# A change to a kernel

A Trainium2 kernel in Tile. Each change is traced through the code before it is run; then its result is given, and at the end why.

## The inputs

From the reference program:

~~~python
D_MODEL = 1024
BATCH = 1
SEQ = 256
DEPTH = 1
CHUNK = 64
Q_BLOCK = 2 * CHUNK
HEAD_DIM = 64
CONV_CH = 256
CONV_W = 3
SB_HEADS = 6
FOX_HEADS = 6
SB_DIM = SB_HEADS * HEAD_DIM
FOX_DIM = FOX_HEADS * HEAD_DIM
D_MIX = CONV_CH + SB_DIM + FOX_DIM
D_IN = 3 * CONV_CH + 3 * SB_DIM + 3 * FOX_DIM + FOX_HEADS
N_MOD = 6
N_EXPERTS = 32
TOP_K = 4
D_EXPERT = D_MODEL
SWIGLU_ALPHA = 1.702
SWIGLU_LIMIT = 7.0
EPS = 1e-6
kernel_name = 'hybrid_conv_stickbreak_fox_moe_adaln'
_drawn_inputs = setup_inputs
def setup_inputs(seed: int = 0) -> dict:
    key = jax.random.key(seed)
    ks = jax.random.split(key, 24)
    nrm = jax.random.normal
    f32 = jnp.float32
    L, D, E = DEPTH, D_MODEL, N_EXPERTS
    return {
        'x': nrm(ks[0], (BATCH, SEQ, D), f32),
        'c': nrm(ks[1], (BATCH, D), f32),
        'norm1_g': 1.0 + 0.05 * nrm(ks[2], (L, D), f32),
        'w_ada': 0.5 * D ** -0.5 * nrm(ks[3], (L, D, N_MOD * D), f32),
        'b_ada': 0.02 * nrm(ks[4], (L, N_MOD * D), f32),
        'w_in': D ** -0.5 * nrm(ks[5], (L, D, D_IN), f32),
        'conv_w': CONV_W ** -0.5 * nrm(ks[6], (L, CONV_W, CONV_CH), f32),
        'sb_q_g': 1.0 + 0.05 * nrm(ks[7], (L, HEAD_DIM), f32),
        'sb_k_g': 1.0 + 0.05 * nrm(ks[8], (L, HEAD_DIM), f32),
        'fox_q_g': 1.0 + 0.05 * nrm(ks[9], (L, HEAD_DIM), f32),
        'fox_k_g': 1.0 + 0.05 * nrm(ks[10], (L, HEAD_DIM), f32),
        'fox_f_b': 2.0 + 0.5 * nrm(ks[11], (L, FOX_HEADS), f32),
        'out_norm_g': 1.0 + 0.05 * nrm(ks[12], (L, D_MIX), f32),
        'w_out': D_MIX ** -0.5 * nrm(ks[13], (L, D_MIX, D), f32),
        'norm2_g': 1.0 + 0.05 * nrm(ks[14], (L, D), f32),
        'router_w': D ** -0.5 * nrm(ks[15], (L, D, E), f32),
        'router_b': 0.01 * nrm(ks[16], (L, E), f32),
        'w_mlp1': D ** -0.5 * nrm(ks[17], (L, E, D, 2 * D_EXPERT), f32),
        'b_mlp1': 0.01 * nrm(ks[18], (L, E, 2 * D_EXPERT), f32),
        'w_mlp2': D_EXPERT ** -0.5 * nrm(ks[19], (L, E, D_EXPERT, D), f32),
        'b_mlp2': 0.01 * nrm(ks[20], (L, E, D), f32),
    }
def setup_inputs(seed=0):
    import zlib
    import numpy as np
    out = dict(_drawn_inputs(seed))
    spreads = {}
    factors = {'sb_q_g': 5.896,
     'sb_k_g': 6.644,
     'fox_q_g': 6.262,
     'fox_k_g': 5.046,
     'router_b': 3.484,
     'b_mlp1': 28.214,
     'b_mlp2': 34.867}
    for name, (base, spread) in spreads.items():
        noise = np.random.default_rng([zlib.crc32(name.encode()), seed]).standard_normal(out[name].shape)
        drawn = base * np.exp(spread * noise) if base else spread * noise
        out[name] = __import__('jax').numpy.asarray(drawn.astype(out[name].dtype))
    for name, factor in factors.items():
        out[name] = (out[name] * factor).astype(out[name].dtype)
    return out
~~~

## The kernel

This version passes the check below. Parts that the changes do not touch are left out, as marked.

~~~python
import itertools
from contextlib import ExitStack, nullcontext
import concourse.bass as bass
import concourse.tile as tile
from concourse import mybir
from concourse.masks import make_identity
from concourse._compat import with_exitstack
F32 = mybir.dt.float32
F32R = mybir.dt.float32r
BF16 = mybir.dt.bfloat16
I32 = mybir.dt.int32
U32 = mybir.dt.uint32
AF = mybir.ActivationFunctionType
ALU = mybir.AluOpType
AX = mybir.AxisListType
PSUM = bass.MemoryType.PSUM
P = 128
D = 1024
KD = D // P
S = 256
NT = S // P
NE = 32
TOPK = 4
HD = 64
EPS = 1e-6
BIG = -1.0e30
CH = 2048
KINDS = {"l": 6, "h": 8, "x": 2, "c": 3}
RING = "lllccchhhhhhxhhlllx"
CAP = 64
MORE = ((64, 32), (96, 64), (160, 64), (224, 32))
C_C, C_N1, C_N2, C_ON, C_CW, C_G = 0, 8, 16, 24, 32, 38
C_FB, C_RB, C_BC = 42, 48, 80
NP1 = 128
NB = 3 * D
def bcast(ap, n):
    return ap.rearrange("p (a o) -> p a o", o=1).to_broadcast([ap.shape[0], ap.shape[1], n])
@with_exitstack
def trunk(ctx: ExitStack, tc: tile.TileContext, x_d, p1_d, p2_d, be_d, ada_d, win_d, wout_d, w1_d, w2_d, out_d):
    nc = tc.nc
    const = ctx.enter_context(tc.tile_pool(name="const", bufs=1))
    ring = ctx.enter_context(tc.tile_pool(name="ring", bufs=2))
    tmp = ctx.enter_context(tc.tile_pool(name="tmp", bufs=2))
    sm = ctx.enter_context(tc.tile_pool(name="sm", bufs=2))
    psA = ctx.enter_context(tc.tile_pool(name="psA", bufs=2, space=PSUM))
    psB = ctx.enter_context(tc.tile_pool(name="psB", bufs=2, space=PSUM))
    def big(kind, name):
        return ring.tile([P, CH], F32, tag=kind, bufs=KINDS[kind], name=name)
    def t4(name):
        return tmp.tile([P, 1536], F32, tag="t4", bufs=1, name=name)
    def t2k(name, dtype=F32):
        return tmp.tile([P, 512], dtype, tag="t2", name=name)
    def t4o(name):
        return tmp.tile([P, 1024], F32, tag="o", bufs=1, name=name)
    def t1k(name, tag="aT"):
        return sm.tile([P, 256], F32, tag=tag, name=name)
    def pa(name):
        return psA.tile([P, 2, 512], F32, tag="A", name=name)
    def pj(name):
        return psB.tile([P, 512], F32, tag="J", name=name)
    def pb(name):
        return psB.tile([P, 512], F32, tag="B", name=name)
    last = []
    def mm(out, lhsT, rhs, start, stop):
        last[:] = [nc.tensor.matmul(out, lhsT, rhs, start=start, stop=stop, skip_group_check=True).ins]
    def turn(out, in_):
        last[:] = [nc.tensor.transpose(out, in_, ident).ins]
    def queue(*stages):
        for stage in stages:
            with tc.issue_after(last[0]) if last else nullcontext():
                stage()
    def mm3(out, lhsT, rhs, start, stop):
        for i, j in ((0, 0), (0, 1), (1, 0)):
            mm(out, lhsT[i].bitcast(F32R), rhs[j].bitcast(F32R), start and i + j == 0, stop and i == 1)
    def load(src, name, p=P, kind="l"):
        t = big(kind, name)[0:p, 0:src.shape[1]]
        nc.sync.dma_start(t, src)
        return t
    def split(t, name):
        hi, lo = big("h", f"{name}h"), big("h", f"{name}l")
        for i in range(2):
            cs = slice(i * CH // 2, (i + 1) * CH // 2)
            nc.scalar.copy(hi[:, cs].bitcast(F32R), t[:, cs])
            nc.vector.tensor_tensor(lo[:, cs].bitcast(F32R), t[:, cs], hi[:, cs], op=ALU.subtract)
        return hi, lo
    def view(pair, pattern, **kw):
        return tuple(t.rearrange(pattern, **kw) for t in pair)
    nc.scalar.preload_act_table_set("natural_log_exp_and_others")
    p1 = sm.tile([P, NP1], F32, tag="ox", name="p1")
    nc.scalar.dma_start(p1, p1_d)
    xr = const.tile([P, NT, D], F32, name="xr")
    nc.sync.dma_start(xr, x_d.rearrange("(t p) d -> p t d", p=P))
    fw, ba, rw = (t1k(*n) for n in (("fw", "sc"), ("ba",), ("rw",)))
    ident = const.tile([P, P], F32, name="ident")
    make_identity(nc, ident)
    ident3 = const.tile([3 * NE, NE], BF16, name="ident3")
# ... lines 97 to 99 left out
    one = const.tile([P, 1], F32, name="one")
# ... lines 101 to 103 left out
    ONGT = masks[:, 5:7, :]
    NSB = masks[:, 7:10, :]
    NFX = masks[:, 10:13, :]
# ... lines 107 to 110 left out
    def keep(out, src, fill, sign, op):
        nc.gpsimd.affine_select(out=out, in_=src, compare_op=op, fill=fill, base=0,
                                pattern=[[-sign, P]], channel_multiplier=sign)
    LE = sm.tile([P, P], F32, tag="ox", name="LE")
# ... lines 115 to 118 left out
    GT = ONGT[:, 1, :]
# ... lines 120 to 126 left out
    SEL = const.tile([P, 1], F32, name="SEL")
# ... lines 128 to 130 left out
    SELE = const.tile([P, NE], F32, name="SELE")
# ... lines 132 to 135 left out
    slots = const.tile([P, CAP + 32], F32, name="slots")
    iote = const.tile([P, NE], F32, name="iote")
    for t, base in ((slots, 1), (iote, 0)):
# ... lines 139 to 142 left out
    epsc = const.tile([P, 1], F32, name="epsc")
    nc.vector.memset(epsc, EPS)
    def rsqrt_mean(out, in_, n):
        nc.scalar.activation(out, in_, AF.Ln, scale=1.0 / n, bias=epsc)
        nc.scalar.activation(out, out, AF.Exp, scale=-0.5)
# ... lines 148 to 154 left out
    for name in order.split():
# ... lines 156 to 160 left out
        else:
            tiles, src = {"a": (ada, ada_d), "w": (win, win_d), "o": (wout, wout_d)}[kind]
            tiles[c] = load(src[c], name)
    parts = {}
    silu = const.tile([P, KD], F32, name="silu")
    nc.scalar.activation(silu, p1[:, C_C:C_C + KD], AF.Exp, scale=-1.0)
    nc.vector.tensor_scalar(silu, silu, 1.0, None, op0=ALU.add)
    nc.vector.reciprocal(silu, silu)
    nc.vector.tensor_mul(silu, silu, p1[:, C_C:C_C + KD])
    def ada_pe(c, ps):
        w = ada[c].rearrange("p (k n) -> p k n", k=KD)
        for h in range(2):
            for j in range(4):
                k = 2 * j + h
                mm(ps[32 * j:32 * j + 32, :], silu[:, k:k + 1].to_broadcast([P, 32]), w[:, k, :], h == 0, h == 1)
    def ada_dve(c, part):
        w = ada[c].rearrange("p (k n) -> p k n", k=KD)
        nc.vector.tensor_scalar(part, w[:, 0], silu[:, 0:1], None, op0=ALU.mult)
        for k in range(1, KD):
            nc.vector.scalar_tensor_tensor(part, w[:, k], silu[:, k:k + 1], part, op0=ALU.mult, op1=ALU.add)
    def ada_cols(m, c, cols, gain, ps, parts, add):
        for i, part in enumerate(parts):
            for j in range(2):
                mm(ps[:, 2 * i + j:2 * i + j + 1], part[:, j * P:(j + 1) * P], add, True, True)
        cs = slice(2 * c, 2 * c + 2)
        bias = p1[:, C_BC + 8 * m:C_BC + 8 * m + 16].rearrange("p (m k) -> p m k", m=2)
        nc.vector.tensor_tensor(cols[:, :, cs], ps.rearrange("p (m k) -> p m k", m=2), bias[:, :, cs], op=ALU.add)
        nc.vector.scalar_tensor_tensor(cols[:, 1, cs], cols[:, 1, cs], 1.0, p1[:, gain + 2 * c:gain + 2 * c + 2],
                                       op0=ALU.add, op1=ALU.mult)
    xn2 = const.tile([P, NT, D], F32, name="xn2")
    scratch = itertools.cycle((xn2[:, 0, :], xn2[:, 1, :]))
    for t in range(NT):
        ss = sm.tile([P, 1], F32, tag="ss", name=f"n1ss{t}")
        nc.scalar.activation(t4(f"n1j{t}")[:, 0:D], xr[:, t, :], AF.Square, accum_out=ss)
        rsqrt_mean(ss, ss, D)
        nc.vector.tensor_scalar(xn[:, t, :], xr[:, t, :], ss, None, op0=ALU.mult)
    ts1 = const.tile([P, 2, KD], F32, name="ts1")
    t1, s1 = ts1[:, 0, :], ts1[:, 1, :]
    turned1 = {}
    def turn1(c):
        turned1[c] = pb(f"hTps{c}").rearrange("p (k s) -> p k s", k=2)
        for i in range(2):
            for t in range(NT):
                k = 2 * c + i
                turn(turned1[c][:, i, t * P:(t + 1) * P], xn[:, t, k * P:(k + 1) * P])
    def ada1(c):
        parts[c] = pa(f"adaps{c}"), t2k(f"part{c}").rearrange("p (m n) -> p m n", m=2)
        ps, part = parts[c]
        for m in range(2):
            ada_pe(4 * m + c, ps[:, m, 0:256])
        nc.scalar.copy(part, ps[:, :, 0:256])
    def modulated1(c):
        ps, part = parts.pop(c)
        ada_cols(0, c, ts1, C_N1, ps[:, 0, 256:260], (part[:, 0, :], part[:, 1, :]), SEL)
        for i in range(2):
            k = 2 * c + i
            tr = turned1[c][:, i, :]
            nc.vector.tensor_scalar(hT[:, k, :], tr, s1[:, k:k + 1], t1[:, k:k + 1], op0=ALU.mult, op1=ALU.add)
            nc.scalar.copy(hT2[0][:, k, :].bitcast(F32R), hT[:, k, :])
            nc.vector.tensor_tensor(hT2[1][:, k, :].bitcast(F32R), hT[:, k, :], hT2[0][:, k, :], op=ALU.subtract)
    gains = const.tile([P, 4], F32, name="gains")
    nc.vector.tensor_copy(gains, p1[:, C_G:C_G + 4])
    for j in (0, 2):
        nc.vector.tensor_scalar(gains[:, j:j + 1], p1[:, C_G + j:C_G + j + 1], HD ** -0.5, None, op0=ALU.mult)
    class Proj:
        def __init__(self, c, ps=None):
            self.c, self.ps = c, pj(f"pr{c}") if ps is None else ps
            self.w = view(split(win[c], f"win{c}"), "p (k n) -> p k n", k=KD)
            self.k = 0
        def steps(self, n=KD):
            a, b = (hT2, self.w) if 6 <= self.c <= 8 else (self.w, hT2)
            for k in range(self.k, self.k + n):
                for j in range(2):
                    mm3(self.ps[:, j * S:(j + 1) * S], [x[:, k, j * P:(j + 1) * P] for x in a], [x[:, k, :] for x in b],
                        k == 0 and j == 0, k == KD - 1)
            self.k += n
            return self.ps
    def proj(c):
        return Proj(c).steps()
    def v_cols(ps, c):
        at = (c - 6) * S
        nc.scalar.copy(v[:, :, at:at + S], ps.rearrange("p (t n) -> p t n", t=NT))
    def qk_norm(ps, i):
        sq = t2k(f"qksq{i}")
        nc.scalar.activation(sq, ps, AF.Square)
        ps2 = pb(f"qkss{i}")
        mm(ps2, BD, sq, True, True)
        rsqrt_mean(sq, ps2, HD)
        mixer, pair = i // 3, i % 3
        for j in range(2):
            nc.vector.scalar_tensor_tensor(qk[mixer][:, 2 * pair + j, :], ps[:, j * S:(j + 1) * S],
                                           gains[:, 2 * mixer + j:2 * mixer + j + 1],
                                           sq[:, j * S:(j + 1) * S], op0=ALU.mult, op1=ALU.mult)
    def two(t):
        return t[:, 0:768].rearrange("p (h s) -> p h s", h=2), t[:, 1024:1792].rearrange("p (h s) -> p h s", h=2)
    def sb_scores(pair):
        q, k = qk[0][:, 2 * pair, :], qk[0][:, 2 * pair + 1, :]
        ps = pa(f"sb{pair}")
# ... lines 259 to 268 left out
        nc.scalar.activation(e, e, AF.Exp, scale=-1.0)
        nc.scalar.activation(e, e, AF.Ln, bias=1.0)
# ... lines 271 to 275 left out
    def sb_weights(ps, e, r):
        for j in range(2):
            mm(ps[:, j, 0:384], NGE, r[:, j, :], False, False)
            mm(ps[:, j, P:S], nones, r[:, j, 256:384], False, True)
        for j in range(2):
            nc.vector.tensor_tensor(e[:, j, :], ps[:, j, 0:384], NSB.rearrange("p b s -> p (b s)"), op=ALU.add)
        nc.scalar.activation(e, e, AF.Exp)
        return e
    def values(w, chunk):
        ps = pb(f"pv{chunk}")
        head = 2 * (chunk - 2)
        for t in range(NT):
            for j in range(2):
                o = ps[64 * j:64 * j + 64, 0:256] if t == 0 else ps[64 * j:64 * j + 64, P:S]
                rhs = w[:, j, 0:256] if t == 0 else w[:, j, 256:384]
                mm(o, v[:, t, (head + j) * HD:(head + j + 1) * HD], rhs, t == 0, t == 1)
        sq = next(scratch)
        nc.scalar.copy(sq[:, 512:512 + S], ps[:, 0:S])
        nc.scalar.activation(sq[:, 0:S], sq[:, 512:512 + S], AF.Square)
        return sq
    def head_norm(sq, chunk):
        ps = pb(f"hnps{chunk}")
        mm(ps[:, 0:S], BD, sq[:, 0:S], True, True)
        rsqrt_mean(sq[:, 256:256 + S], ps[:, 0:S], HD)
        nc.vector.scalar_tensor_tensor(yT[:, chunk, :], sq[:, 512:512 + S], p1[:, C_ON + chunk:C_ON + chunk + 1],
                                       sq[:, 256:256 + S], op0=ALU.mult, op1=ALU.mult)
    logf = const.tile([P, NT, 6], F32, name="logf")
    def forget_gate():
        ps = pb("flog")
# ... lines 305 to 308 left out
        part = sm.tile([P, 256], F32, tag="part", name="flogp")
        nc.scalar.copy(part, ps[:, :S])
        ps = pb("flogt")
        for t in range(NT):
            mm(ps[:, 8 * t:8 * t + 6], part[:, t * P:(t + 1) * P], SEL6, True, True)
        f = sm.tile([P, NT, 6], F32, tag="f", name="f")
        g = sm.tile([P, NT, 6], F32, tag="f", name="g")
# ... lines 316 to 319 left out
        nc.scalar.activation(g, g, AF.Exp, scale=-1.0)
        nc.scalar.activation(g, g, AF.Ln, bias=1.0)
        nc.vector.scalar_tensor_tensor(logf, f, 0.0, g, op0=ALU.min, op1=ALU.subtract)
    def fox_scores(pair):
# ... lines 324 to 330 left out
        ps = pa(f"fx{pair}")
# ... lines 332 to 343 left out
        st = sm.tile([P, 2, 3, 2], F32, tag="st", name=f"st{pair}")
        for j in range(2):
# ... lines 346 to 349 left out
            for b, cols in ((0, slice(0, P)), (1, slice(P, 384))):
                nc.scalar.activation(w[:, j, cols], w[:, j, cols], AF.Exp, bias=st[:, j, 0, b:b + 1],
                                     accum_out=st[:, j, 1, b:b + 1])
            nc.vector.reciprocal(st[:, j, 2, :], st[:, j, 1, :])
            for b, cols in ((0, slice(0, P)), (1, slice(P, 384))):
                nc.vector.tensor_scalar(w[:, j, cols], w[:, j, cols], st[:, j, 2, b:b + 1], None, op0=ALU.mult)
        return tt, w
    def fox_weights(tt, w, pair):
        ps = pa(f"fxT{pair}")
        wT = tt[:, 0:768].rearrange("p (h s) -> p h s", h=2)
        for j in range(2):
            for b in range(3):
                turn(ps[:, j, b * P:(b + 1) * P], w[:, j, b * P:(b + 1) * P])
        nc.scalar.copy(wT, ps[:, :, 0:384])
        return wT
    def conv_taps(ps, b):
        tt = next(scratch)
        nc.scalar.copy(tt[:, 0:S], ps[:, 0:S])
        vp = tt[:, 256:256 + S + 2]
        nc.vector.memset(vp[:, 0:2], 0.0)
        nc.vector.tensor_mul(vp[:, 2:], tt[:, 0:S], ps[:, S:2 * S])
        cw = p1[:, C_CW + 3 * b:C_CW + 3 * b + 3]
        y = sm.tile([P, S], F32, tag="part", name=f"cy{b}")
        nc.vector.tensor_scalar(y, vp[:, 0:S], cw[:, 0:1], None, op0=ALU.mult)
        nc.vector.scalar_tensor_tensor(y, vp[:, 1:S + 1], cw[:, 1:2], y, op0=ALU.mult, op1=ALU.add)
        nc.vector.scalar_tensor_tensor(y, vp[:, 2:S + 2], cw[:, 2:3], y, op0=ALU.mult, op1=ALU.add)
        return y
    def conv_out(ps, y, b):
        sq = next(scratch)
        nc.vector.tensor_mul(sq[:, 512:512 + S], y, ps[:, b * S:(b + 1) * S])
        nc.scalar.activation(sq[:, 0:S], sq[:, 512:512 + S], AF.Square)
        return sq
    g1 = sm.tile([P, D], F32, tag="xg", bufs=1, name="g1")
    g2 = const.tile([P, 512], F32, name="g2")
    g2q = const.tile([P, 256], F32, name="g2q")
    ts2 = const.tile([P, 2, KD], F32, name="ts2")
    t2, s2 = ts2[:, 0, :], ts2[:, 1, :]
    def rows(m, c):
        ps = pb(f"adaps{m}{c}")[:, 0:256]
        ada_pe(4 * m + c, ps)
        if m == 5 and c == 0:
            parts[m] = t4("part5")
        parts[m, c] = parts[m][:, 256 * c:256 * c + 256] if m == 5 else sm.tile([P, 256], F32, tag="part", name=f"part{m}{c}")
        nc.scalar.copy(parts[m, c], ps)
    def gate_row(m, c):
        ps = pb(f"row{m}{c}")[:, 0:256]
        row = c if m == 2 else 4 + c
        mm(ps, SEL.to_broadcast([P, P]), parts.pop((m, c)), True, False)
        mm(ps, ident[:, row:row + 1].to_broadcast([P, P]), ba, False, True)
        if m == 2:
            nc.scalar.copy(g1[:, 256 * c:256 * c + 256], ps)
        else:
            r = slice(0, 64) if c < 2 else slice(64, 128)
            nc.scalar.copy(g2[r, 256 * (c % 2):256 * (c % 2) + 256], ps[r, :])
            nc.scalar.copy(g2q[32 * c:32 * c + 32, :], ps[32 * c:32 * c + 32, :])
    def cols2(m, c):
        parts[m, c] = xn2[:, m - 3, 768:D] if c % 2 else t1k(f"part{m}{c}", "partp")
        ada_dve(4 * m + c, parts[m, c])
    def mod2(c):
        ada_cols(3, c, ts2, C_N2, pb(f"ac2{c}")[:, 0:4], [parts.pop((m, c)) for m in (3, 4)], one)
    ops = {}
    def out_proj(t, ks, first=False, last=False, ns=(0, 1)):
        if t not in ops:
            ops[t] = pa(f"op{t}")
        ps = ops[t]
        for i, k in enumerate(ks):
            for n in ns:
                mm(ps[:, n, :], yT[:, k, t * P:(t + 1) * P], wout[k // 2][:, k % 2 * D + n * 512:k % 2 * D + (n + 1) * 512],
                   first and i == 0, last and i == len(ks) - 1)
    be = const.tile([3 * NE, NB], BF16, name="be")
    def biases(i):
        r = raw[i]
        cs = slice(2 * D * i, 2 * D * i + r.shape[1])
        nc.scalar.copy(be[:, cs], r)
        for p in (2 * NE, NE):
            nc.vector.tensor_tensor(r[0:p], r[0:p], be[0:p, cs], op=ALU.subtract)
            nc.scalar.copy(be[0:p, cs], r[0:p])
    two_ps = pa("pr17")
    early = {}
    def begin(c, ps=None):
        early[c] = Proj(c, ps)
    def steps(c, n=KD):
        early[c].steps(n - early[c].k)
# ... lines 433 to 529 left out
    cols2(4, 3)
    out_proj(0, (2, 3), first=True)
    head_norm(d5, 7)
    head_norm(d6, 0)
    rows(5, 3)
    d7 = conv_out(a11, y1, 1)
    out_proj(0, (4, 5))
    head_norm(d7, 1)
    mod2(3)
    out_proj(0, (6, 7, 0, 1), last=True)
    lg = const.tile([P, NT, NE], F32, name="lg")
    top = const.tile([P, NT, 8], F32, name="top")
    idx = const.tile([P, NT, 8], U32, name="idx")
    idf = const.tile([P, NT, 8], F32, name="idf")
    tw = const.tile([P, NT, 8], F32, name="tw")
    rs = const.tile([P, NT, 3], F32, name="rs")
    mask = const.tile([P, NT, NE], F32, name="mask")
    gate = const.tile([P, NT, NE], F32, name="gate")
    ss2 = const.tile([P, NT, 2], F32, name="ss2")
    def residual(t, n):
        cs = slice(512 * n, 512 * n + 512)
        y = t2k(f"n2j{t}{n}")
        nc.vector.tensor_mul(y, ops[t][:, n, :], g1[:, cs])
        nc.vector.tensor_add(xr[:, t, cs], xr[:, t, cs], y)
        nc.scalar.activation(y, xr[:, t, cs], AF.Square, accum_out=ss2[:, t, n:n + 1])
    rstd2 = const.tile([P, NT], F32, name="rstd2")
    def norm2(t):
        r = rstd2[:, t:t + 1]
        nc.vector.tensor_add(r, ss2[:, t, 0:1], ss2[:, t, 1:2])
        rsqrt_mean(r, r, D)
        nc.scalar.activation(xn2[:, t, 0:512], xr[:, t, 0:512], AF.Copy, scale=r)
        nc.vector.tensor_scalar(xn2[:, t, 512:D], xr[:, t, 512:D], r, None, op0=ALU.mult)
    h2T = {}
    def turned2(t):
        h2T[t] = (sm.tile([P, D], F32, tag="xg", bufs=1, name="h2T") if t else t4o("h2T0")).rearrange("p (k s) -> p k s", k=KD)
        for b in range(2):
            ps = pb(f"h2ps{t}{b}")
            for i in range(4):
                k = 4 * b + i
                turn(ps[:, i * P:(i + 1) * P], xr[:, t, k * P:(k + 1) * P])
            o = h2T[t][:, 4 * b:4 * b + 4, :]
            ps = ps.rearrange("p (k s) -> p k s", k=4)
            if b:
                nc.vector.tensor_copy(o, ps)
            else:
                nc.scalar.copy(o, ps)
    logits = {}
    def logit(t):
        ps = pb(f"lg{t}")
        for h in range(2):
            for j in range(4):
                k = 4 * h + j
                mm(ps[32 * j:32 * j + 32, 0:P], rw[:, NE * k:NE * (k + 1)], h2T[t][:, k, :], h == 0, h == 1)
        part = sm.tile([P, 256], F32, tag="part", name=f"lgp{t}")
        nc.scalar.copy(part[:, 0:P], ps[:, 0:P])
        logits[t] = part
    def route(t):
        ps = pb(f"lgt{t}")
        mm(ps[:, 0:NE], logits[t][:, 0:P], SELE, True, True)
        nc.vector.scalar_tensor_tensor(lg[:, t, :], ps[:, 0:NE], rstd2[:, t:t + 1], rc, op0=ALU.mult, op1=ALU.add)
        nc.vector.max(top[:, t, :], lg[:, t, :])
        nc.vector.max_index(idx[:, t, :], top[:, t, :], lg[:, t, :])
        nc.vector.tensor_copy(idf[:, t, :], idx[:, t, :])
        for i in range(TOPK):
            which = idf[:, t, i:i + 1]
            if i == 0:
                nc.vector.tensor_scalar(mask[:, t, :], iote, which, None, op0=ALU.is_equal)
            else:
                nc.vector.scalar_tensor_tensor(mask[:, t, :], iote, which, mask[:, t, :], op0=ALU.is_equal, op1=ALU.add)
    def gates(t):
        nc.vector.tensor_scalar(rs[:, t, 0:1], top[:, t, 0:1], -1.0, None, op0=ALU.mult)
        nc.scalar.activation(tw[:, t, 0:TOPK], top[:, t, 0:TOPK], AF.Exp, bias=rs[:, t, 0:1],
                             accum_out=rs[:, t, 1:2])
        nc.vector.reciprocal(rs[:, t, 2:3], rs[:, t, 1:2])
        nc.vector.tensor_scalar(tw[:, t, 0:TOPK], tw[:, t, 0:TOPK], rs[:, t, 2:3], None, op0=ALU.mult)
        for i in range(TOPK):
            which = idf[:, t, i:i + 1]
            w = tw[:, t, i:i + 1]
            if i == 0:
                nc.vector.tensor_scalar(gate[:, t, :], iote, which, w, op0=ALU.is_equal, op1=ALU.mult)
            else:
                gi = sm.tile([P, NE], F32, tag="gi", name=f"gi{t}{i}")
                nc.vector.tensor_scalar(gi, iote, which, w, op0=ALU.is_equal, op1=ALU.mult)
                nc.vector.tensor_add(gate[:, t, :], gate[:, t, :], gi)
    rc = const.tile([P, NE], F32, name="rc")
    ps = pb("rc")
    for k in range(KD):
        mm(ps[:, 0:NE], t2[:, k:k + 1].to_broadcast([P, P]), rw[:, NE * k:NE * (k + 1)], k == 0, k == KD - 1)
    nc.vector.tensor_tensor(rc, ps[:, 0:NE], p1[:, C_RB:C_RB + NE], op=ALU.add)
    rwk = rw.rearrange("p (k n) -> p k n", k=KD)
    nc.vector.tensor_tensor(rwk, rwk, bcast(s2, NE), op=ALU.mult)
    for n in range(2):
        residual(0, n)
    pos = const.tile([P, NT, NE], F32, name="pos")
    def place(t):
        ps = pb(f"pos{t}")[:, 0:NE]
        if t:
            mm(ps, one.to_broadcast([P, P]), mask[:, 0, :], True, False)
        mm(ps, LE, mask[:, t, :], t == 0, True)
        nc.vector.tensor_tensor(pos[:, t, :], ps, mask[:, t, :], op=ALU.mult)
    def onehot(oh, base, m, es, pos):
        at = slots[:, base:base + m].rearrange("p (o c) -> p o c", o=1).to_broadcast([P, len(es), m])
        nc.vector.tensor_tensor(oh, at, bcast(pos[:, es[0]:es[0] + len(es)], m), op=ALU.is_equal)
    def gather(ps, oh, t, w):
        for k in range(KD):
            mm(ps[:, k * w:(k + 1) * w], xn2[:, t, k * P:(k + 1) * P], oh.rearrange("p e c -> p (e c)"),
               t == 0 and k * w % 512 == 0, t == NT - 1)
    def modulated2(xg, ps, w):
        for k in range(KD):
            o = xg[:, k].rearrange("p e c -> p (e c)")
            if k % 2:
                nc.vector.tensor_scalar(o, ps[:, k * w:(k + 1) * w], s2[:, k:k + 1], t2[:, k:k + 1],
                                        op0=ALU.mult, op1=ALU.add)
            else:
                nc.scalar.activation(o, ps[:, k * w:(k + 1) * w], AF.Identity, scale=s2[:, k:k + 1], bias=t2[:, k:k + 1])
    def slots_first(sc, og, name):
        ps = pb(f"og{name}")
        for t in range(NT):
            turn(ps[:, t * P:(t + 1) * P], og[:, t].rearrange("p e c -> p (e c)"))
        nc.scalar.copy(sc, ps[:, 0:S])
    ready = {}
    class Prepare:
        def __init__(self, e):
            self.e = e
            self.oh = sm.tile([P, NT, 2, CAP], F32, tag="part", name=f"oh{e}")
            self.ps = pa(f"xg{e}").rearrange("p b m -> p (b m)")
        def half(self, t):
            onehot(self.oh[:, t], 0, CAP, [self.e, self.e + 1], pos[:, t])
            gather(self.ps, self.oh[:, t], t, 2 * CAP)
        def rest(self):
            e = self.e
            xg = sm.tile([P, KD, 2, CAP], F32, tag="xg", bufs=1, name=f"xg{e}")
            modulated2(xg, self.ps, 2 * CAP)
            og = sm.tile([P, NT, 2, CAP], F32, tag="part", name=f"og{e}")
            ox = sm.tile([P, NT, 2, 32], F32, tag="ox", name=f"ox{e}")
            sc = sm.tile([P, S], F32, tag="sc", name=f"sc{e}")
            for t in range(NT):
                if e == 0:
                    gates(t)
                onehot(ox[:, t], CAP, 32, [e, e + 1], pos[:, t])
                nc.vector.tensor_tensor(og[:, t], self.oh[:, t], bcast(gate[:, t, e:e + 2], CAP), op=ALU.mult)
            slots_first(sc, og, e)
            for i in range(2):
                ready[e + i] = xg[:, :, i, :], sc, ox[:, :, i, :]
    def prepare(e):
        p = Prepare(e)
        for t in range(NT):
            p.half(t)
        p.rest()
    out_proj(1, range(KD), True, True, (0,))
    turned2(0)
    norm2(0)
    residual(1, 0)
    out_proj(1, range(0, 4), True, False, (1,))
    logit(0)
    route(0)
    out_proj(1, range(4, KD), False, True, (1,))
    residual(1, 1)
    p0 = Prepare(0)
    queue(lambda: place(0), lambda: gate_row(5, 0), lambda: turned2(1), lambda: norm2(1), lambda: logit(1), lambda: route(1), lambda: p0.half(0), lambda: gate_row(5, 1), lambda: place(1), lambda: gate_row(5, 2), lambda: p0.half(1), lambda: gate_row(5, 3))
    ps = pb("cnt")
    for t in range(NT):
        mm(ps[0:1, 0:NE], one, mask[:, t, :], t == 0, t == NT - 1)
    cnt = const.tile([1, NE], I32, name="cnt")
    p0.rest()
    nc.vector.tensor_copy(cnt, ps[0:1, 0:NE])
    w1s, w2s = {}, {}
    todo = [(e, i) for e in range(NE) for i in range(12)]
    def prefetch(n):
        for _ in range(min(n, len(todo))):
            e, i = todo.pop(0)
            t = big(RING[(12 * e + i) % len(RING)], f"we{e}_{i}")
            nc.sync.dma_start(t, w1_d[e, i] if i < 8 else w2_d[e, i - 8])
            (w1s if i < 8 else w2s).setdefault(e, []).append(t)
    prefetch(len(RING))
    def inner(x, m):
        c = P // m // 2
        return x.rearrange("p (h s c n) -> p h c s n", h=2, s=2, c=c), c
    def first(u, e, G, xg, m, name, a=None):
        n = 512 * m // P
        jobs = [(ident3[:, e:e + 1].to_broadcast([3 * NE, m]), be[:, G * D:(G + 1) * D])]
        for k in range(KD):
            jobs.append((xg[:, k], w1s[e][4 * G + k // 2][:, k % 2 * D:(k % 2 + 1) * D]))
        for i, (lhsT, w) in enumerate(jobs):
            w, c = inner(w, m)
            for q in range(P // m):
                mm(u[m * q:m * q + m, 0:2 * n].rearrange("p (s n) -> p s n", s=2), lhsT, w[:, q // c, q % c],
                   i == 0, i == KD)
        t = t2k(f"sw{name}")
        gl, sg = t[:, 0:n], t[:, n:2 * n]
        if a is None:
            a = t1k(f"a{name}", "partp")
        ln = a[:, 0:n]
        nc.vector.tensor_scalar(gl, u[:, 0:n], 7.0, None, op0=ALU.min)
        nc.scalar.activation(sg, gl, AF.Sigmoid, scale=1.702)
        nc.vector.tensor_scalar(ln, u[:, n:2 * n], 7.0, -7.0, op0=ALU.min, op1=ALU.max)
        nc.vector.scalar_tensor_tensor(ln, ln, 1.0, gl, op0=ALU.add, op1=ALU.mult)
        nc.vector.tensor_mul(ln, ln, sg)
        return ln
    def turned(ln, m, aT, name):
        n = 512 * m // P
        ps = pb(f"aT{name}")
        for j in range(n // P):
            turn(ps[:, j * P:(j + 1) * P], ln[:, j * P:(j + 1) * P])
        nc.scalar.copy(aT.rearrange("p j s -> p (j s)"), ps[:, 0:n])
    def second(ps, e, G, aT, m):
        n = D * m // P
        jobs = [] if G else [(ident3[:, e:e + 1].to_broadcast([3 * NE, m]), be[:, 2 * D:3 * D])]
        k = 4 * G
        for q in range(P // m):
            for j in range(n // 2 // P):
                jobs.append((aT[:, j, m * q:m * q + m], w2s[e][k // 2][:, k % 2 * D:(k % 2 + 1) * D]))
                k += 1
        for i, (lhsT, w) in enumerate(jobs):
            for q in range(P // m):
                mm(ps[m * q:m * q + m, 0:n], lhsT, w[:, q * n:(q + 1) * n], G == 0 and i == 0, G == 1 and i == len(jobs) - 1)
    def scatter(o, sc, name):
        for t in range(NT):
            y = pa(f"y{name}_{t}")
            for h in range(2):
                mm(y[:, h, :], sc[:, t * P:(t + 1) * P], o[:, h * 512:h * 512 + 512], True, True)
            nc.vector.tensor_add(xr[:, t, :], xr[:, t, :], y.rearrange("p h m -> p (h m)"))
    def gather32(xg, oh, name):
        ps = pb(f"xg{name}")[:, 0:256]
        for t in range(NT):
            x = xn2[:, t, :].rearrange("p (k q i) -> p q k i", k=KD, q=4)
            for q in range(4):
                mm(ps[32 * q:32 * q + 32, :].rearrange("p (k i) -> p k i", k=KD), oh[:, t], x[:, q], t == 0, t == 1)
        nc.vector.transpose(xg.rearrange("p k c -> p (k c)"), ps)
        nc.vector.tensor_tensor(xg, xg, bcast(s2, 32), op=ALU.mult)
        nc.vector.tensor_tensor(xg, xg, bcast(t2, 32), op=ALU.add)
    def more(e, base, m):
        name = f"{e}_{base}"
        n, c = D * m // P, P // m
        ov = t4(f"ov{name}")
        a, sc = ov[:, 0:256], ov[:, 256:512]
        xg = ov[:, 512:512 + KD * m].rearrange("p (k c) -> p k c", k=KD)
        aT = ov[:, 1024:1024 + KD * m].rearrange("p (g j s) -> p g j s", g=2, s=P)
        og = ov[:, 1024:1280].rearrange("p (t e c) -> p t e c", t=NT, e=c)
        if base == CAP:
            oh = ready[e][2]
        else:
            oh = ov[:, 0:NT * m].rearrange("p (t e c) -> p t e c", t=NT, e=1)
            past = sm.tile([P, NT, 1], F32, tag="past", bufs=1, name=f"past{name}")
            nc.vector.tensor_scalar(past, pos[:, :, e:e + 1], float(base), None, op0=ALU.subtract)
            for t in range(NT):
                onehot(oh[:, t], 0, m, [0], past[:, t])
            oh = oh[:, :, 0, :]
        if m == 32:
            gather32(xg, oh, name)
        else:
            ps = pa(f"xg{name}").rearrange("p b m -> p (b m)")
            for t in range(NT):
                gather(ps, oh[:, t].rearrange("p (e c) -> p e c", e=1), t, m)
            modulated2(xg.rearrange("p k (e c) -> p k e c", e=1), ps, m)
        for t in range(NT):
            nc.vector.tensor_scalar(og[:, t], oh[:, t:t + 1, :].to_broadcast([P, c, m]), gate[:, t, e:e + 1], None, op0=ALU.mult)
        slots_first(sc, og, name)
        us = pa(f"u{name}")
        for G in range(2):
            turned(first(us[:, G, :], e, G, xg, m, f"{name}_{G}", a), m, aT[:, G], f"{name}_{G}")
        ps = pa(f"o{name}")[:, 0, :]
        for G in range(2):
            second(ps, e, G, aT[:, G], m)
        o = ov[:, 512:512 + n]
        nc.vector.tensor_mul(o, ps[:, 0:n], g2 if c == 2 else g2q)
        for t in range(NT):
            for i in range(c // 2):
                y = pa(f"y{name}_{t}{i}")
                for h in range(2):
                    r = slice(m * (2 * i + h), m * (2 * i + h) + m)
                    mm(y[:, h, 0:n], sc[r, t * P:(t + 1) * P], o[r, :], True, True)
                x = xr[:, t, 2 * i * n:2 * (i + 1) * n].rearrange("p (h n) -> p h n", h=2)
                nc.vector.tensor_add(x, x, y[:, :, 0:n])
    def if_more(n_e, e, blocks=MORE):
        with tc.If(n_e > blocks[0][0]):
            more(e, *blocks[0])
            if blocks[1:]:
                if_more(n_e, e, blocks[1:])
    late = None
    for e in range(NE):
        if e:
            prefetch(4)
        xg, sc, _ = ready[e]
        aT = [t1k(f"aT{e}_{G}").rearrange("p (j s) -> p j s", j=2) for G in range(2)]
        with tc.issue_after(last[0]) if e else nullcontext():
            a = first(pj(f"u{e}_0"), e, 0, xg, CAP, f"{e}_0")
        if late:
            scatter(*late)
        turned(a, CAP, aT[0], f"{e}_0")
        a = first(pj(f"u{e}_1"), e, 1, xg, CAP, f"{e}_1")
        if e % 2 and e + 1 < NE:
            prepare(e + 1)
        ps = pj(f"o{e}")
        if e:
            second(ps, e, 0, aT[0], CAP)
        n_e = nc.values_load(cnt[0:1, e:e + 1], min_val=0, max_val=S)
        if_more(n_e, e)
        if e == 0:
            second(ps, e, 0, aT[0], CAP)
        prefetch(8)
        turned(a, CAP, aT[1], f"{e}_1")
        second(ps, e, 1, aT[1], CAP)
        if e % 2 == 0:
            o = t4o(f"o{e}")
        for h in range(2):
            r = slice(64 * h, 64 * h + 64)
            nc.vector.tensor_mul(o[64 * (e % 2):64 * (e % 2) + 64, 512 * h:512 * h + 512], ps[r, :], g2[r, :])
        late = (o, sc, str(e)) if e % 2 else None
        del w1s[e], w2s[e]
    o, sc, _ = late
    ys = [pa(f"y{t}") for t in range(NT)]
    for h in range(2):
        cs = slice(512 * h, 512 * h + 512)
        for t in range(NT):
            mm(ys[t][:, h, :], sc[:, t * P:(t + 1) * P], o[:, cs], True, True)
            nc.vector.tensor_add(xr[:, t, cs], xr[:, t, cs], ys[t][:, h, :])
            (nc.sync, nc.scalar)[t].dma_start(out_d[t * P:(t + 1) * P, cs], xr[:, t, cs])
def _layout(inp):
    import numpy as np
    f = {k: np.asarray(v) for k, v in inp.items()}
    def cols(v, n=P):
        return v.reshape(-1, n).T
    def rows(v, n):
        return np.broadcast_to(v.reshape(1, -1), (P, n))
    def pad(v):
        return np.concatenate([v, np.zeros((P - v.shape[0], v.shape[1]), np.float32)], 0)
    w_in = f["w_in"][0]
    twice = lambda v: np.concatenate([v, v]).reshape(P, 1)
# ... lines 859 to 868 left out
    be = np.concatenate([np.concatenate([b1, f["b_mlp2"][0]], axis=1)] * 3)
# ... lines 870 to 880 left out
    win = np.concatenate([w_in[:, a:a + n] for a, n in pick], axis=1)
    def blocks(w, n):
        return w.reshape(KD, P, -1, n).transpose(2, 1, 0, 3).reshape(-1, P, KD * n)
    return {
# ... lines 885 to 890 left out
def kernel(**inputs):
    import numpy as np
    import concourse.bacc as bacc
    from concourse.bass_utils import run_bass_kernel_spmd
    arrays = {f"in_{k}": np.ascontiguousarray(v) for k, v in _layout(inputs).items()}
    nc = bacc.Bacc("TRN2", target_bir_lowering=False, num_devices=1)
    args = [nc.dram_tensor(k, v.shape, mybir.dt.from_np(v.dtype), kind="ExternalInput").ap() for k, v in arrays.items()]
    args.append(nc.dram_tensor("out", (S, D), F32, kind="ExternalOutput").ap())
    with tile.TileContext(nc) as tc:
        trunk(tc, *args)
    r = run_bass_kernel_spmd(nc, [arrays], core_ids=[0])
    return r.results[0]["out"].reshape(1, S, D)
~~~

## The check

Each version is built for the chip and then run in the instruction-level simulator with its race detector on. The run must end, and the outputs must be finite and agree with the reference within bounds. A version can fail by a data race, a semaphore race, a deadlock, NaN or inf, wrong values, a read of memory that it has not written, or a refusal by the build. The simulator fills memory that was never written with NaN and refuses most reads of bytes that still belong to an earlier tile. Tile gives a tile its slot at its first write; tiles of one tag take their slots in the order in which the code first writes them, while other ready work may be reordered; a deadlock over slots is found when the kernel is built.

## Change 1, to the kernel above

~~~diff
--- before.py
+++ after.py
@@ -25,8 +25,8 @@
 EPS = 1e-6
 BIG = -1.0e30
 CH = 2048
-KINDS = {"l": 6, "h": 8, "x": 2, "c": 3}
-RING = "lllccchhhhhhxhhlllx"
+KINDS = {"l": 7, "h": 8, "x": 2, "c": 3}
+RING = "llllccchhhhhhxhhlllx"
 CAP = 64
 MORE = ((64, 32), (96, 64), (160, 64), (224, 32))
 C_C, C_N1, C_N2, C_ON, C_CW, C_G = 0, 8, 16, 24, 32, 38
@@ -46,8 +46,6 @@
     psB = ctx.enter_context(tc.tile_pool(name="psB", bufs=2, space=PSUM))
     def big(kind, name):
         return ring.tile([P, CH], F32, tag=kind, bufs=KINDS[kind], name=name)
-    def t4(name):
-        return tmp.tile([P, 1536], F32, tag="t4", bufs=1, name=name)
     def t2k(name, dtype=F32):
         return tmp.tile([P, 512], dtype, tag="t2", name=name)
     def t4o(name):
@@ -191,7 +189,7 @@
     scratch = itertools.cycle((xn2[:, 0, :], xn2[:, 1, :]))
     for t in range(NT):
         ss = sm.tile([P, 1], F32, tag="ss", name=f"n1ss{t}")
-        nc.scalar.activation(t4(f"n1j{t}")[:, 0:D], xr[:, t, :], AF.Square, accum_out=ss)
+        nc.scalar.activation(xn2[:, t, :], xr[:, t, :], AF.Square, accum_out=ss)
         rsqrt_mean(ss, ss, D)
         nc.vector.tensor_scalar(xn[:, t, :], xr[:, t, :], ss, None, op0=ALU.mult)
     ts1 = const.tile([P, 2, KD], F32, name="ts1")
@@ -381,15 +379,12 @@
         return sq
     g1 = sm.tile([P, D], F32, tag="xg", bufs=1, name="g1")
     g2 = const.tile([P, 512], F32, name="g2")
-    g2q = const.tile([P, 256], F32, name="g2q")
     ts2 = const.tile([P, 2, KD], F32, name="ts2")
     t2, s2 = ts2[:, 0, :], ts2[:, 1, :]
     def rows(m, c):
         ps = pb(f"adaps{m}{c}")[:, 0:256]
         ada_pe(4 * m + c, ps)
-        if m == 5 and c == 0:
-            parts[m] = t4("part5")
-        parts[m, c] = parts[m][:, 256 * c:256 * c + 256] if m == 5 else sm.tile([P, 256], F32, tag="part", name=f"part{m}{c}")
+        parts[m, c] = t1k(f"part{m}{c}", "part" if m == 2 else "sc" if c < 2 else "partp")
         nc.scalar.copy(parts[m, c], ps)
     def gate_row(m, c):
         ps = pb(f"row{m}{c}")[:, 0:256]
@@ -401,7 +396,6 @@
         else:
             r = slice(0, 64) if c < 2 else slice(64, 128)
             nc.scalar.copy(g2[r, 256 * (c % 2):256 * (c % 2) + 256], ps[r, :])
-            nc.scalar.copy(g2q[32 * c:32 * c + 32, :], ps[32 * c:32 * c + 32, :])
     def cols2(m, c):
         parts[m, c] = xn2[:, m - 3, 768:D] if c % 2 else t1k(f"part{m}{c}", "partp")
         ada_dve(4 * m + c, parts[m, c])
@@ -537,13 +531,6 @@
     head_norm(d7, 1)
     mod2(3)
     out_proj(0, (6, 7, 0, 1), last=True)
-    lg = const.tile([P, NT, NE], F32, name="lg")
-    top = const.tile([P, NT, 8], F32, name="top")
-    idx = const.tile([P, NT, 8], U32, name="idx")
-    idf = const.tile([P, NT, 8], F32, name="idf")
-    tw = const.tile([P, NT, 8], F32, name="tw")
-    rs = const.tile([P, NT, 3], F32, name="rs")
-    mask = const.tile([P, NT, NE], F32, name="mask")
     gate = const.tile([P, NT, NE], F32, name="gate")
     ss2 = const.tile([P, NT, 2], F32, name="ss2")
     def residual(t, n):
@@ -574,6 +561,14 @@
             else:
                 nc.scalar.copy(o, ps)
     logits = {}
+    lg, mask, gi, top, idx, idf, tw, rs = [], [], [], [], [], [], [], []
+    def router_tiles():
+        all_ = t4o("router")
+        at = 0
+        for out, n in ((lg, NE), (mask, NE), (gi, NE), (top, 8), (idx, 8), (idf, 8), (tw, 8), (rs, 3)):
+            for t in range(NT):
+                out.append(all_[:, at:at + n])
+                at += n
     def logit(t):
         ps = pb(f"lg{t}")
         for h in range(2):
@@ -586,31 +581,30 @@
     def route(t):
         ps = pb(f"lgt{t}")
         mm(ps[:, 0:NE], logits[t][:, 0:P], SELE, True, True)
-        nc.vector.scalar_tensor_tensor(lg[:, t, :], ps[:, 0:NE], rstd2[:, t:t + 1], rc, op0=ALU.mult, op1=ALU.add)
-        nc.vector.max(top[:, t, :], lg[:, t, :])
-        nc.vector.max_index(idx[:, t, :], top[:, t, :], lg[:, t, :])
-        nc.vector.tensor_copy(idf[:, t, :], idx[:, t, :])
+        nc.vector.scalar_tensor_tensor(lg[t], ps[:, 0:NE], rstd2[:, t:t + 1], rc, op0=ALU.mult, op1=ALU.add)
+        nc.vector.max(top[t], lg[t])
+        nc.vector.max_index(idx[t].bitcast(U32), top[t], lg[t])
+        nc.vector.tensor_copy(idf[t], idx[t].bitcast(U32))
         for i in range(TOPK):
-            which = idf[:, t, i:i + 1]
+            which = idf[t][:, i:i + 1]
             if i == 0:
-                nc.vector.tensor_scalar(mask[:, t, :], iote, which, None, op0=ALU.is_equal)
+                nc.vector.tensor_scalar(mask[t], iote, which, None, op0=ALU.is_equal)
             else:
-                nc.vector.scalar_tensor_tensor(mask[:, t, :], iote, which, mask[:, t, :], op0=ALU.is_equal, op1=ALU.add)
+                nc.vector.scalar_tensor_tensor(mask[t], iote, which, mask[t], op0=ALU.is_equal, op1=ALU.add)
     def gates(t):
-        nc.vector.tensor_scalar(rs[:, t, 0:1], top[:, t, 0:1], -1.0, None, op0=ALU.mult)
-        nc.scalar.activation(tw[:, t, 0:TOPK], top[:, t, 0:TOPK], AF.Exp, bias=rs[:, t, 0:1],
-                             accum_out=rs[:, t, 1:2])
-        nc.vector.reciprocal(rs[:, t, 2:3], rs[:, t, 1:2])
-        nc.vector.tensor_scalar(tw[:, t, 0:TOPK], tw[:, t, 0:TOPK], rs[:, t, 2:3], None, op0=ALU.mult)
+        nc.vector.tensor_scalar(rs[t][:, 0:1], top[t][:, 0:1], -1.0, None, op0=ALU.mult)
+        nc.scalar.activation(tw[t][:, 0:TOPK], top[t][:, 0:TOPK], AF.Exp, bias=rs[t][:, 0:1],
+                             accum_out=rs[t][:, 1:2])
+        nc.vector.reciprocal(rs[t][:, 2:3], rs[t][:, 1:2])
+        nc.vector.tensor_scalar(tw[t][:, 0:TOPK], tw[t][:, 0:TOPK], rs[t][:, 2:3], None, op0=ALU.mult)
         for i in range(TOPK):
-            which = idf[:, t, i:i + 1]
-            w = tw[:, t, i:i + 1]
+            which = idf[t][:, i:i + 1]
+            w = tw[t][:, i:i + 1]
             if i == 0:
                 nc.vector.tensor_scalar(gate[:, t, :], iote, which, w, op0=ALU.is_equal, op1=ALU.mult)
             else:
-                gi = sm.tile([P, NE], F32, tag="gi", name=f"gi{t}{i}")
-                nc.vector.tensor_scalar(gi, iote, which, w, op0=ALU.is_equal, op1=ALU.mult)
-                nc.vector.tensor_add(gate[:, t, :], gate[:, t, :], gi)
+                nc.vector.tensor_scalar(gi[t], iote, which, w, op0=ALU.is_equal, op1=ALU.mult)
+                nc.vector.tensor_add(gate[:, t, :], gate[:, t, :], gi[t])
     rc = const.tile([P, NE], F32, name="rc")
     ps = pb("rc")
     for k in range(KD):
@@ -624,9 +618,9 @@
     def place(t):
         ps = pb(f"pos{t}")[:, 0:NE]
         if t:
-            mm(ps, one.to_broadcast([P, P]), mask[:, 0, :], True, False)
-        mm(ps, LE, mask[:, t, :], t == 0, True)
-        nc.vector.tensor_tensor(pos[:, t, :], ps, mask[:, t, :], op=ALU.mult)
+            mm(ps, one.to_broadcast([P, P]), mask[0], True, False)
+        mm(ps, LE, mask[t], t == 0, True)
+        nc.vector.tensor_tensor(pos[:, t, :], ps, mask[t], op=ALU.mult)
     def onehot(oh, base, m, es, pos):
         at = slots[:, base:base + m].rearrange("p (o c) -> p o c", o=1).to_broadcast([P, len(es), m])
         nc.vector.tensor_tensor(oh, at, bcast(pos[:, es[0]:es[0] + len(es)], m), op=ALU.is_equal)
@@ -682,6 +676,7 @@
     residual(1, 0)
     out_proj(1, range(0, 4), True, False, (1,))
     logit(0)
+    router_tiles()
     route(0)
     out_proj(1, range(4, KD), False, True, (1,))
     residual(1, 1)
@@ -689,7 +684,7 @@
     queue(lambda: place(0), lambda: gate_row(5, 0), lambda: turned2(1), lambda: norm2(1), lambda: logit(1), lambda: route(1), lambda: p0.half(0), lambda: gate_row(5, 1), lambda: place(1), lambda: gate_row(5, 2), lambda: p0.half(1), lambda: gate_row(5, 3))
     ps = pb("cnt")
     for t in range(NT):
-        mm(ps[0:1, 0:NE], one, mask[:, t, :], t == 0, t == NT - 1)
+        mm(ps[0:1, 0:NE], one, mask[t], t == 0, t == NT - 1)
     cnt = const.tile([1, NE], I32, name="cnt")
     p0.rest()
     nc.vector.tensor_copy(cnt, ps[0:1, 0:NE])
@@ -758,18 +753,17 @@
         nc.vector.transpose(xg.rearrange("p k c -> p (k c)"), ps)
         nc.vector.tensor_tensor(xg, xg, bcast(s2, 32), op=ALU.mult)
         nc.vector.tensor_tensor(xg, xg, bcast(t2, 32), op=ALU.add)
-    def more(e, base, m):
+    def more(e, aT, base, m):
         name = f"{e}_{base}"
         n, c = D * m // P, P // m
-        ov = t4(f"ov{name}")
-        a, sc = ov[:, 0:256], ov[:, 256:512]
-        xg = ov[:, 512:512 + KD * m].rearrange("p (k c) -> p k c", k=KD)
-        aT = ov[:, 1024:1024 + KD * m].rearrange("p (g j s) -> p g j s", g=2, s=P)
-        og = ov[:, 1024:1280].rearrange("p (t e c) -> p t e c", t=NT, e=c)
+        xg = t2k(f"xg{name}")[:, 0:KD * m].rearrange("p (k c) -> p k c", k=KD)
+        og, sc = (t1k(f"{x}{name}", "part") for x in ("og", "sc"))
+        og = og.rearrange("p (t e c) -> p t e c", t=NT, e=c)
+        a = t1k(f"a{name}", "partp")
         if base == CAP:
             oh = ready[e][2]
         else:
-            oh = ov[:, 0:NT * m].rearrange("p (t e c) -> p t e c", t=NT, e=1)
+            oh = a[:, 0:NT * m].rearrange("p (t e c) -> p t e c", t=NT, e=1)
             past = sm.tile([P, NT, 1], F32, tag="past", bufs=1, name=f"past{name}")
             nc.vector.tensor_scalar(past, pos[:, :, e:e + 1], float(base), None, op0=ALU.subtract)
             for t in range(NT):
@@ -786,13 +780,29 @@
             nc.vector.tensor_scalar(og[:, t], oh[:, t:t + 1, :].to_broadcast([P, c, m]), gate[:, t, e:e + 1], None, op0=ALU.mult)
         slots_first(sc, og, name)
         us = pa(f"u{name}")
-        for G in range(2):
-            turned(first(us[:, G, :], e, G, xg, m, f"{name}_{G}", a), m, aT[:, G], f"{name}_{G}")
         ps = pa(f"o{name}")[:, 0, :]
-        for G in range(2):
-            second(ps, e, G, aT[:, G], m)
-        o = ov[:, 512:512 + n]
-        nc.vector.tensor_mul(o, ps[:, 0:n], g2 if c == 2 else g2q)
+        half = [slice(n // 2 * G % 256, n // 2 * G % 256 + n // 2) for G in range(2)]
+        def inner_columns(G):
+            first(us[:, G, :], e, G, xg, m, f"{name}_{G}", a[:, half[G]])
+        def result(G):
+            x = aT[:, half[G]].rearrange("p (j s) -> p j s", s=P)
+            turned(a[:, half[G]], m, x, f"{name}_{G}")
+            second(ps, e, G, x, m)
+        inner_columns(0)
+        if m == 32:
+            inner_columns(1)
+            result(0)
+        else:
+            result(0)
+            inner_columns(1)
+        result(1)
+        o = t2k(f"o{name}")[:, 0:n]
+        if c == 2:
+            nc.vector.tensor_mul(o, ps[:, 0:n], g2)
+        else:
+            for q in range(c):
+                r = slice(m * q, m * q + m)
+                nc.vector.tensor_mul(o[r, :], ps[r, 0:n], g2[r, q % 2 * n:q % 2 * n + n])
         for t in range(NT):
             for i in range(c // 2):
                 y = pa(f"y{name}_{t}{i}")
@@ -801,11 +811,11 @@
                     mm(y[:, h, 0:n], sc[r, t * P:(t + 1) * P], o[r, :], True, True)
                 x = xr[:, t, 2 * i * n:2 * (i + 1) * n].rearrange("p (h n) -> p h n", h=2)
                 nc.vector.tensor_add(x, x, y[:, :, 0:n])
-    def if_more(n_e, e, blocks=MORE):
+    def if_more(n_e, e, aT, blocks=MORE):
         with tc.If(n_e > blocks[0][0]):
-            more(e, *blocks[0])
+            more(e, aT, *blocks[0])
             if blocks[1:]:
-                if_more(n_e, e, blocks[1:])
+                if_more(n_e, e, aT, blocks[1:])
     late = None
     for e in range(NE):
         if e:
@@ -824,7 +834,7 @@
         if e:
             second(ps, e, 0, aT[0], CAP)
         n_e = nc.values_load(cnt[0:1, e:e + 1], min_val=0, max_val=S)
-        if_more(n_e, e)
+        if_more(n_e, e, t1k(f"aT{e}"))
         if e == 0:
             second(ps, e, 0, aT[0], CAP)
         prefetch(8)
~~~

### Trace

1. The hunks, in order.
- `KINDS["l"]` goes from 6 to 7 and `RING` from 19 to 20 letters.
- `t4` (tag "t4", 6144 bytes) goes; the norm-1 square lands in `xn2[:, t, :]`.
- `g2q` goes. `rows` puts its row-5 parts in tags "sc" (c = 0, 1) and "partp" (c = 2, 3).
- Seven const router tiles and tag "gi" go. Slices of one `t4o("router")` (tag "o", one slot) replace them in `route`, `gates`, `place` and the count.
- `more` takes its buffers from "t2", "part", "partp" and a passed "aT" tile. The two G halves are reordered, and g2q's product becomes four quarter products of `g2`.
- `if_more` passes on `t1k(f"aT{e}")`.

2. Space. Added: 2048 × 4 = 8192 bytes. Removed: 6144 (t4), 1024 (g2q), 256 + 256 (lg, mask), 4 × 64 (top, idx, idf, tw), 24 (rs) and 2 × 128 (gi), which is 8216. No new tag appears, so the total shrinks by 24 bytes or a little more with padding. Space closes.

3. Ring. `"llllccchhhhhhxhhlllx"` has l 4 + 3 = 7, c 3, h 6 + 2 = 8, x 2: it matches `KINDS`. The first prefetch issues tiles 0–19. At e = 0, `prefetch(8)` issues 20–27, which follow tiles 0–7, `w1s[0]`. Both `first` calls and `if_more` stand before it, so these are read already. At e = 1, `prefetch(4)` issues 28–31 over tiles 8–11, `w2s[0]`, read by the end of e = 0. For e = 15 the eight are 200–207 over 180–187, w1 of 15. At the end `min(n, len(todo))` stops it: 384 tiles in all. Kinds repeat with period 20, so each new tile meets its own kind. No cycle.

4. Does the square's dump into `xn2` harm a reader? It writes 1024 columns per t and nothing reads them. Conv scratch, `cols2` and `norm2` write xn2 afterwards; Tile orders these overlaps.

5. Row-5 parts. `fw` is also in "sc", two slots. Parts 50 and 51 stay until `gate_row(5, 0)` and `gate_row(5, 1)` in the queue. The next "sc" tile is sc0, in `p0.rest()`, after the queue. `fw` belongs to the forget gate; its partly hidden use delays part 51 at most until that read. "partp" holds parts 52 and 53 until `gate_row(5, 3)`. Its next printed user is `first` in the expert loop. Before them come the even `cols2` tiles, whose readers are `mod2(0)` and `mod2(2)`. Would `rows(5, 2)` standing ahead of `cols2(3, 2)` block? Two column tiles would then contend with a held row tile. The visible tail has `cols2(4, 3)` before `rows(5, 3)`; the earlier calls are left out. This remains a small open risk.

6. Router tile. Widths per t: 3 × 32 + 4 × 8 + 3 = 131, twice 262, inside 1024. The lists fill at `router_tiles()`, just before `route(0)`. Tag "o" last held h2T0, read by `logit(0)`, whose matmuls precede. First write: `lg[0]`. Then top from lg, idx from both, idf from idx, mask from idf: each is written before its read. `idx[t].bitcast(U32)` is used on both the write and the read, so the bits agree. `gi[t]` is written before each add; rs and tw come from `gates`. Last readers are `gates(1)` in `p0.rest()` and the count's matmul, all before `o0` is written at the end of e = 0. One slot suffices. Offsets are multiples of four bytes, which meets the alignment rule of the Trainium skill's SBUF page.

7. `more`, m = 32, base 64. n = 256, c = 4. xg is 256 of 512 columns; og and sc are 256 each. `half` = 0:128 and 128:256. `inner_columns(0)` and `(1)` fill separate halves of `a` (`first` has n = 128). `result` turns one 128 × 128 block each into its own half of aT, and `second` asks for n // 2 // P = 1 block. Correct.

8. m = 64, base 96. n = 512, c = 2. `half` = 0:256 twice, since 256 % 256 = 0. Does G = 1 destroy G = 0? The else branch runs `result(0)` before `inner_columns(1)`, so a was turned; `result(1)`'s write to aT follows `second` of G = 0 in code, and Tile tracks that write after read. `oh = a[:, 0:128]` is read by the gather and og before `first` writes a. The overlap is ordered.

9. Accumulation. For m = 64, `first(us[:, 1, :])` now falls between the two `second` groups. By the Trainium skill's PSUM page a first matmul clears bits only in its own bank and quadrants; `us` bank 1 and `ps` are different tiles, so o's sum survives.

10. Slots inside `more`. A: gather's xg is dead after `modulated2`; us and o are the two live tiles; y comes after us is read out and o multiplied. `ps` in the closures is the o tile, as it is rebound before they are called. t2: xg and one sw live, the next sw over the earlier, o after. partp: the outer `a` of G = 1 lives across the If, leaving one slot, and each `more` uses one. part: `prepare(e + 1)` finishes oh and og before, so og and sc have both. Nested blocks start after the outer ones' last reads.

11. aT. Order of first writes: aT{e}_0, aT{e} inside the If, aT{e}_1 after it. At e = 0, aT0_0 lives across the If because its `second` comes later; aT0 has the other slot, vacated by `ba` or `rw` (last read in `gate_row(5, 3)` and `logit(1)`). aT0_1 then takes a freed one. At e = 1, `second(ps, e, 0, aT[0], CAP)` precedes the If. At e = 31 likewise. The tile is created outside and first written inside the outermost If, then reused by nested ones; this is a new shape for the builder, but every access lies in that one unit, with the next "aT" write behind it.

12. Gates. The old rule put row q at partitions 32q. `g2` rows 0–63 hold rows 0 and 1 in columns 0:256 and 256:512; rows 64–127 hold 2 and 3. `g2[r, q % 2 * n ...]` with n = 256 gives rows 0, 1, 2, 3 for q = 0..3. One input is PSUM, one SBUF, on the same quadrant start. Legal and equal.

13. Weighing. No certain fault was met. What remains is hidden call order for the "partp" and "sc" tiles (a deadlock at build) and the outside-made aT tile. The riskiest new access is `a[:, half[G]]` at m = 64, closed by `result(0)` preceding `inner_columns(1)`. The forecast is a pass, with deadlock as the leading alternative.

Verdict before the run: it passes the check (chance of passing: 82 in 100).

### Result

The version deadlocked.

~~~text
DeadlockException: Deadlock detected!
Tile ox4_4212 (needed by I-4214, InstTensorTensor from kernel.py::626) is waiting for a slot of tag 'ox' of pool 'sm' (bufs=2); all of that tag's slots are held by ox0_1835, ox2_2719.
Tile we1_8_2592 (needed by I-2593, InstDMACopy from kernel.py::697) is waiting for a slot of tag 'l' of pool 'ring' (bufs=7); all of that tag's slots are held by we0_0_1868, we0_1_1870, we0_2_1872, we0_3_1874, we1_4_1900, we1_5_1902, we1_6_1904.
Tile we2_0_2600 (needed by I-2601, InstDMACopy from kernel.py::697) is waiting for a slot of tag 'c' of pool 'ring' (bufs=3); all of that tag's slots are held by we0_4_1876, we0_5_1878, we0_6_1880.
Tile we2_3_2606 (needed by I-2607, InstDMACopy from kernel.py::697) is waiting for a slot of tag 'h' of pool 'ring' (bufs=8); all of that tag's slots are held by we0_10_1888, we0_11_1890, we0_7_1882, we0_8_1884, we0_9_1886, we1_0_1892, we1_2_1896, we1_3_1898.
Tile a0_64_1986 (needed by I-1982, BassTileConditionalBlock from kernel.py::815) is waiting for a slot of tag 'partp' of pool 'sm' (bufs=2); only 1 of that tag's slots is held (by a0_1_1960), but this control-flow block can't start until as many are free as its body uses.
Tile we2_9_3357 (needed by I-3358, InstDMACopy from kernel.py::697) is waiting for a slot of tag 'x' of pool 'ring' (bufs=2); all of that tag's slots are held by we1_1_1894, we1_7_1906.
If the tiles on a line above must be live at the same time, raise bufs= for their tag or give some of them another tag.
  line 909, in kernel: with tile.TileContext(nc) as tc:
~~~

## Trying a fix

The block of `if_more` at expert 0 cannot start. It needs tag "partp", two slots, of which `a0_1` holds one until `turned(a, CAP, aT[1], f"{e}_1")` after the block. The change's `a = t1k(f"a{name}", "partp")` in `more` makes a new tile at each nested level: bases 64, 96, 160, 224. Their demand is evidently counted as both slots, though step 10 allowed one. Block and `turned` then wait for each other. `ox4` and the waiting ring tiles, all for later experts, follow from this. The body must need one "partp" slot only. One tile passed through every level, as `aT` already is, supplies that without space; turning `a0_1` earlier would fill both "aT" slots before `aT0`. The nested "part" pairs have no holder across the block.

~~~diff
--- before.py
+++ after.py
@@ -754,5 +754,5 @@
         nc.vector.tensor_tensor(xg, xg, bcast(s2, 32), op=ALU.mult)
         nc.vector.tensor_tensor(xg, xg, bcast(t2, 32), op=ALU.add)
-    def more(e, aT, base, m):
+    def more(e, a, aT, base, m):
         name = f"{e}_{base}"
         n, c = D * m // P, P // m
@@ -760,5 +760,4 @@
         og, sc = (t1k(f"{x}{name}", "part") for x in ("og", "sc"))
         og = og.rearrange("p (t e c) -> p t e c", t=NT, e=c)
-        a = t1k(f"a{name}", "partp")
         if base == CAP:
             oh = ready[e][2]
@@ -812,9 +811,9 @@
                 x = xr[:, t, 2 * i * n:2 * (i + 1) * n].rearrange("p (h n) -> p h n", h=2)
                 nc.vector.tensor_add(x, x, y[:, :, 0:n])
-    def if_more(n_e, e, aT, blocks=MORE):
+    def if_more(n_e, e, a, aT, blocks=MORE):
         with tc.If(n_e > blocks[0][0]):
-            more(e, aT, *blocks[0])
+            more(e, a, aT, *blocks[0])
             if blocks[1:]:
-                if_more(n_e, e, aT, blocks[1:])
+                if_more(n_e, e, a, aT, blocks[1:])
     late = None
     for e in range(NE):
@@ -835,5 +834,5 @@
             second(ps, e, 0, aT[0], CAP)
         n_e = nc.values_load(cnt[0:1, e:e + 1], min_val=0, max_val=S)
-        if_more(n_e, e, t1k(f"aT{e}"))
+        if_more(n_e, e, t1k(f"ax{e}", "partp"), t1k(f"aT{e}"))
         if e == 0:
             second(ps, e, 0, aT[0], CAP)
~~~

The block now asks for one "partp" slot beside `a0_1`, and for one "aT" slot beside `aT0_0`, so it can start. Space is unchanged. Nested levels rewrite the shared tile only after the outer level's `turned` has read it, and Tile orders that overlap. The remaining risk is that tiles made outside and first written inside a block are handled otherwise, or that a second shortage, hidden by this one, appears. A pass is likely. Chance of passing: 84 in 100.

The patched version passed the check.

The run confirms that the shared `a` tile cures the build deadlock; it was not run on a chip. It does not show the exact formula by which the body's demand is counted. Given up are separate `a` tiles for the nested levels; no other part of the change goes. `turned` waits for the block because the "aT" and "B" tiles that it writes come after the block's in the order of those tags.

## Why change 1 failed

The deciding rule comes from the message: a conditional block starts only when each tag whose tiles in the body are all first written there has as many free slots, up to its `bufs`, as the whole body uses. The message prints no number, but of two "partp" slots one was free and did not suffice, and each level makes one such tile, so the tiles of the nested levels are counted together. The pass with one shared tile bears this out.

In the first kernel `a` was cut from `ov = t4(...)`, a tag of one slot with no tile held across the block, so the body used no "partp" at all.

On a chip. The build stops while the instructions are being ordered, so no program exists and nothing reaches a chip.

The trace in hindsight. Step 10 went wrong: "the outer `a` of G = 1 lives across the If, leaving one slot, and each `more` uses one." Both halves are right, but it assumed that the four nested blocks could take that slot in turn. It tested slots by what is live at one moment, and did not ask what the whole conditional demands before it starts. Tags "part" and "t2" also have several tiles there, but the printed code holds none of them across the block, and the patched version passed with them unchanged.

Steps 5 and 13 did suspect "partp" and a build deadlock, but looked to the row parts and the left-out call order, and step 13 also to the `aT` tile made outside. That shape passed, and the repair uses it a second time.

To carry over. When scratch inside a Tile conditional moves to a tag shared with code outside, count that tag's tiles over the whole nested body, up to its `bufs` (the first kernel's four `ov` tiles passed with one slot), and compare with the slots not held by other tiles whose last reader comes after the block. One tile made outside and reused by the nested blocks fitted here.
